# Reordering the vector-table transpose and copy among the last token tiles of the opening RMS norm

A Trainium2 kernel in raw Bass, reviewed for correctness before it was run.

## The reference

~~~python
import jax, jax.numpy as jnp
from jax import lax
import numpy as np
D_MODEL = 1024
BATCH = 1
SEQ = 512
DEPTH = 1
CHUNK = 64
Q_BLOCK = 128
N_BRANCH = 3
ATTN_HEADS = 8
ATTN_HEAD_DIM = 64
ATTN_WIDTH = ATTN_HEADS * ATTN_HEAD_DIM
POOL_WINDOWS = (2, 4, 8, 16)
POOL_GROUPS = 4
POOL_WIDTH = 512
POOL_GROUP_DIM = POOL_WIDTH // POOL_GROUPS
CONV_WIDTH = 512
CONV_K = 3
FFN_HIDDEN = -(-(8 * D_MODEL) // (3 * 256)) * 256
RMS_EPS = 1e-6
NEG_INF = -1e30
IN_SPLITS = (ATTN_WIDTH, ATTN_WIDTH, ATTN_WIDTH, ATTN_HEADS, POOL_WIDTH,
             CONV_WIDTH, CONV_WIDTH, CONV_WIDTH, N_BRANCH * D_MODEL)
IN_COLS = sum(IN_SPLITS)
IN_SPLIT_POINTS = tuple(int(p) for p in np.cumsum(IN_SPLITS)[:-1])
kernel_name = "hybrid_fox_pool_shortconv_gated_block"
def rms_norm(x, g):
    xf = x.astype(jnp.float32)
    y = xf * lax.rsqrt(jnp.mean(xf * xf, axis=-1, keepdims=True) + RMS_EPS)
    return (y * g.astype(jnp.float32)).astype(x.dtype)
def forgetting_attention(q, k, v, f_logit, b_f):
    B, S, H, Dh = q.shape
    log_f = jax.nn.log_sigmoid((f_logit + b_f).astype(jnp.float32))
    F = jnp.cumsum(log_f, axis=1)
    F_k = F.transpose(0, 2, 1)
    nblk = S // Q_BLOCK
    q_blocks = q.reshape(B, nblk, Q_BLOCK, H, Dh).swapaxes(0, 1)
    F_q_blocks = F.reshape(B, nblk, Q_BLOCK, H).swapaxes(0, 1)
    q_pos_blocks = jnp.arange(S, dtype=jnp.int32).reshape(nblk, Q_BLOCK)
    k_pos = jnp.arange(S, dtype=jnp.int32)
    scale = Dh ** -0.5
    def one_block(args):
        q_i, F_q_i, pos_i = args
        logits = jnp.einsum('bqhd,bkhd->bhqk', q_i, k).astype(jnp.float32) * scale
        decay = F_q_i.transpose(0, 2, 1)[..., :, None] - F_k[..., None, :]
        mask = k_pos[None, :] <= pos_i[:, None]
        logits = jnp.where(mask, logits + decay, NEG_INF)
        p = jax.nn.softmax(logits, axis=-1)
        return jnp.einsum('bhqk,bkhd->bqhd', p.astype(v.dtype), v)
    out = lax.map(one_block, (q_blocks, F_q_blocks, q_pos_blocks))
    return out.swapaxes(0, 1).reshape(B, S, H * Dh)
def multiscale_pool(u, pool_w, pool_scale):
    B, S, C = u.shape
    uf = u.astype(jnp.float32)
    c0 = jnp.pad(jnp.cumsum(uf, axis=1), ((0, 0), (1, 0), (0, 0)))
    n_avail = jnp.arange(1, S + 1, dtype=jnp.float32)[:, None]
    outs = []
    for g, w in enumerate(POOL_WINDOWS):
        sl = slice(g * POOL_GROUP_DIM, (g + 1) * POOL_GROUP_DIM)
        cg = c0[..., sl]
        lag = jnp.pad(cg, ((0, 0), (w, 0), (0, 0)))[:, :S + 1]
        mean = (cg - lag)[:, 1:] / jnp.minimum(n_avail, float(w))
        outs.append(mean - uf[..., sl])
    d = jnp.stack(outs, axis=2).astype(u.dtype)
    y = jnp.einsum('bsgc,gcd->bsgd', d, pool_w).reshape(B, S, C)
    return y * pool_scale
def short_gated_conv(v, gate_b, gate_c, conv_w):
    C = v.shape[-1]
    z = gate_c * v
    y = lax.conv_general_dilated(z, conv_w[:, None, :], window_strides=(1,),
                                 padding=[(CONV_K - 1, 0)],
                                 dimension_numbers=('NWC', 'WIO', 'NWC'),
                                 feature_group_count=C)
    return gate_b * y
def setup_inputs(seed: int = 0) -> dict:
    key = jax.random.key(seed)
    ks = jax.random.split(key, 18)
    f32 = jnp.float32
    def nrm(k, shape, fan_in):
        return jax.random.normal(k, shape, f32) * (fan_in ** -0.5)
    return {
        "x": jax.random.normal(ks[0], (BATCH, SEQ, D_MODEL), f32),
        "attn_norm": 1.0 + 0.05 * jax.random.normal(ks[1], (DEPTH, D_MODEL), f32),
        "w_in": nrm(ks[2], (DEPTH, D_MODEL, IN_COLS), D_MODEL),
        "b_forget": jax.random.uniform(ks[3], (DEPTH, ATTN_HEADS), f32, 1.0, 4.0),
        "b_gate": 0.1 * jax.random.normal(ks[4], (DEPTH, N_BRANCH * D_MODEL), f32),
        "w_proj_attn": nrm(ks[5], (DEPTH, ATTN_WIDTH, D_MODEL), ATTN_WIDTH),
        "pool_w": nrm(ks[6], (DEPTH, POOL_GROUPS, POOL_GROUP_DIM, POOL_GROUP_DIM), POOL_GROUP_DIM),
        "pool_scale": 1.0 + 0.1 * jax.random.normal(ks[7], (DEPTH, POOL_WIDTH), f32),
        "w_proj_pool": nrm(ks[8], (DEPTH, POOL_WIDTH, D_MODEL), POOL_WIDTH),
        "conv_w": nrm(ks[9], (DEPTH, CONV_K, CONV_WIDTH), CONV_K),
        "w_proj_conv": nrm(ks[10], (DEPTH, CONV_WIDTH, D_MODEL), CONV_WIDTH),
        "w_out": nrm(ks[11], (DEPTH, D_MODEL, D_MODEL), D_MODEL),
        "ffn_norm": 1.0 + 0.05 * jax.random.normal(ks[12], (DEPTH, D_MODEL), f32),
        "w_gate_up": nrm(ks[13], (DEPTH, D_MODEL, 2 * FFN_HIDDEN), D_MODEL),
        "w_down": nrm(ks[14], (DEPTH, FFN_HIDDEN, D_MODEL), FFN_HIDDEN),
        "final_norm": 1.0 + 0.05 * jax.random.normal(ks[15], (D_MODEL,), f32),
    }
def reference(x, attn_norm, w_in, b_forget, b_gate, w_proj_attn, pool_w, pool_scale,
              w_proj_pool, conv_w, w_proj_conv, w_out, ffn_norm, w_gate_up, w_down,
              final_norm):
    B, S, D = x.shape
    for l in range(DEPTH):
        h = rms_norm(x, attn_norm[l])
        proj = h @ w_in[l]
        q, k, v, f_logit, u, cv, cb, cc, g = jnp.split(proj, IN_SPLIT_POINTS, axis=-1)
        heads = (B, S, ATTN_HEADS, ATTN_HEAD_DIM)
        y_a = forgetting_attention(q.reshape(heads), k.reshape(heads), v.reshape(heads),
                                   f_logit, b_forget[l]) @ w_proj_attn[l]
        y_b = multiscale_pool(u, pool_w[l], pool_scale[l]) @ w_proj_pool[l]
        y_c = short_gated_conv(cv, cb, cc, conv_w[l]) @ w_proj_conv[l]
        gates = jax.nn.sigmoid(g + b_gate[l]).reshape(B, S, N_BRANCH, D)
        mixed = gates[..., 0, :] * y_a + gates[..., 1, :] * y_b + gates[..., 2, :] * y_c
        x = x + mixed @ w_out[l]
        h = rms_norm(x, ffn_norm[l])
        a, b = jnp.split(h @ w_gate_up[l], 2, axis=-1)
        x = x + (jax.nn.silu(a) * b) @ w_down[l]
    return rms_norm(x, final_norm)
_drawn_inputs = setup_inputs
def setup_inputs(seed=0):
    import zlib
    import numpy as np
    out = dict(_drawn_inputs(seed))
    spreads = {}
    factors = {}
    for name, (base, spread) in spreads.items():
        noise = np.random.default_rng([zlib.crc32(name.encode()), seed]).standard_normal(out[name].shape)
        drawn = base * np.exp(spread * noise) if base else spread * noise
        out[name] = __import__('jax').numpy.asarray(drawn.astype(out[name].dtype))
    for name, factor in factors.items():
        out[name] = (out[name] * factor).astype(out[name].dtype)
    return out
~~~

## The kernel before

This version passed the check below.

Parts that the change does not touch are left out, as marked.

~~~python
from contextlib import ExitStack
import concourse.bass as bass
from concourse import mybir
ALU = mybir.AluOpType
ACT = mybir.ActivationFunctionType
F32 = mybir.dt.float32
F32R = mybir.dt.float32r
I32 = mybir.dt.int32
AX_X = mybir.AxisListType.X
P = 128
SLOTS = 3
UB = 8
EPS = 1e-6
NEG_INF = -1e30
STAGES = [("norm", 1, 0), ("front", 1, 5), ("pair", 4, 6), ("mix", 1, 6), ("rounds", 1, 90),
          ("out", 1, 8),
          ("ffn_first", 1, 2), ("ffn_head", 1, 6), ("turns", 1, 105),
          ("ffn_last", 1, 6), ("down", 1, 77)]
ROUNDS = [(0, 2)] + [(i, br) for i in range(1, 4) for br in range(3)]
PER_ROUND = 9
PARTS, LOADS = PER_ROUND * len(ROUNDS), 3 * len(ROUNDS)
LATER = ("out", "ffn_first", "ffn_head", "turns")
TURNS = range(4, 19)
PER_TURN = 7
TURN_LOADS = 2 * len(TURNS)
LAST_STAGES = ("ffn_last", "down")
RAISED = {
# ... lines 28 to 73 left out
def hybrid_block(nc, x, attn_norm, w_in, b_forget, b_gate, w_proj_attn, pool_w, pool_scale,
# ... lines 75 to 77 left out
    S, D = x.shape
    H = b_forget.shape[1]
    AW = w_proj_attn.shape[1]
    HD = AW // H
    FH = w_down.shape[1]
    TB, DB, WB, FB = S // P, D // P, AW // P, FH // P
    POOL_WINDOWS = (2, 4, 8, 16)
    PAD = max(POOL_WINDOWS)
    SCALE = float(HD) ** -0.5
# ... lines 87 to 89 left out
    COL_Q, COL_K, COL_V, COL_F = 0, AW, 2 * AW, 3 * AW
    COL_U = COL_F + H
    COL_CV, COL_CB, COL_CC = COL_U + AW, COL_U + 2 * AW, COL_U + 3 * AW
    COL_G = COL_U + 4 * AW
    V_ATTN, V_FFN, V_GATE = 0, DB, 2 * DB
    V_SCALE = V_GATE + 3 * DB
    V_CONV = V_SCALE + WB
    N_VECS = V_CONV + conv_k * WB
    with ExitStack() as ctx:
        def sb(name, shape, dt=F32):
            return ctx.enter_context(nc.sbuf_tensor(name, shape, dt))
        def sem(name):
            return ctx.enter_context(nc.semaphore(name))
# ... lines 103 to 111 left out
        OPERANDS_AT = 16512
        COLS = (DB + FB) * 2 * S + S
# ... lines 114 to 120 left out
        TAIL = 2 * DB * S + 6 * WB * S + 2 * DB * S
# ... lines 122 to 127 left out
        WIDE_AT = 2 * DB * S + 3 * 9 * 2 * P
        wide = nc.alloc_sbuf_tensor_at("wide", [P, DB * S], F32, offset=OPERANDS_AT + 4 * WIDE_AT)
        x2_kept = nc.dram_tensor("x2_kept", [S, D], F32, kind="Internal").ap()
# ... lines 131 to 145 left out
        H_HI, H_LO = opnd(0, DB)
        BR = [opnd(2 * DB * S + 2 * WB * S * b, WB) for b in range(3)]
# ... lines 148 to 150 left out
        VV = [T0 + 8 * S, T0 + 9 * S]
        PT_AT = [0, 4 * P, 7 * P, 9 * P]
        PT_COLS = 11 * P
        PT = [(T0 + 10 * S + 2 * PT_COLS * a, T0 + 10 * S + 2 * PT_COLS * a + PT_COLS)
              for a in range(2)]
        DF = [(PT[0][0] + S * j, PT[0][0] + S * (j + 1)) for j in (0, 2)]
        PW_HI, PW_LO = PT[0][0] + 4 * S, PT[0][0] + 5 * S
        MX_HI, MX_LO = opnd(T0, DB)
        HID = 2 * DB * S
        VECS_AT = S - P
        POOL_MAP = ((5, 1, 1), (6, 1, 1), (7, 1, 1), (5, 2, 2))
# ... lines 162 to 209 left out
        VT, CV, CB, CY, PV_LO, PV = 0, 1, 2, 3, 4, 5
        HALF = D // 2
        ACC = 4
        PARTS_AT, ROUNDS_AT = stage_of("rounds")[0], stage_of("rounds")[0] % SLOTS
        B11, B21, PRJ_A, T2, T1, T3, B22, PRJ_B, T4 = range(PER_ROUND)
        SUM2, SUM3, SUM4, SUM1 = range(4)
        TRIO = ((0, 1, 2), (4, 5, 6))
        YIELDS = (3, 7)
# ... lines 218 to 229 left out
        PLACES = 8
        FOURTH = 2
        TURNS_AT, TURN_SLOT = stage_of("turns")[0], stage_of("turns")[0] % SLOTS
        F11, F21, F2, F1, F3, F22, F4 = range(PER_TURN)
        TRIO2 = ((4, 5, 6), (7, 0, 1))
        GATES_AT, UPS_AT = (3, 5), (4, 0)
        TILES = {v: TURNS[v - 1] // 2 for v in range(1, len(TURNS)) if TURNS[v - 1] % 2}
        SUMMED = list(TILES.values()) + [0, 1, 9, 10]
# ... lines 238 to 259 left out
        JUNK_OUT, JUNK, FG = 5, 2, 4
# ... lines 261 to 264 left out
        F_LOW, F_CONSTS = 32, 12
        vec_rows = work[0:N_VECS, PAD + 5 * S:PAD + 5 * S + P]
        pw_raw = big_y[:, 0:4 * P]
        L_AT = [0, 3 * P, 6 * P, 9 * P]
        L_COLS = 13 * P
        F_AT = 2 * L_COLS
        f_hi, f_lo = [big_y[r:r + H, F_AT:F_AT + S] for r in (0, F_LOW)]
        RSTD, DIAG = big_y[:, 0:S], big_y[:, S:2 * S]
        TW = 2 * P
        S4_, S2_, S3_, S1_, A11, A21, A12, A22 = 0, 1, 2, 3, 4, 5, 7, 8
        TILE = 9 * TW
        R = FB // 2
        RING = 3 * SLOTS
        NU = stage_of("down")[0]
        U_2, U_3, U_4 = NU + 2 * R, NU + 5 * R, NU + 6 * R
        AB, DB_, FB_, EB = (2, 3), (6, 7), (4, 5), (0, 1)
        N1 = 0
        ROWS4 = [(r,) for r in range(4)] + [(r, r + 1) for r in range(4, R - 1, 2)] + [(R - 1,)]
        LATE, LAST = 5, R - 2
        ROWS3 = [(0,)] + [(r, r + 1) for r in range(1, R, 2)]
        QUARTER = HALF // 2
        PIECES = [[(0, HALF)], [(0, HALF)], [(0, HALF)], [(0, QUARTER), (QUARTER, HALF)]]
        LAST_BANKS = AB
        SS_OUT, SS_DOWN, SS_LAST = 48, 56, 20
        SS_SUM, MINUS_HALF = 26, 60
# ... lines 290 to 295 left out
        banks = [ctx.enter_context(nc.psum_tensor(f"bank{b}", [P, S], F32)) for b in range(8)]
# ... lines 297 to 488 left out
                for at, (row, c) in enumerate(blocks):
                    sp.dma_start(raw[:, s, at * HALF:(at + 1) * HALF],
                                 w_down[row * P:(row + 1) * P, c * HALF:(c + 1) * HALF]
                                 ).then_inc(landed[s], 16)
            for r in range(R):
                sp.wait_ge(w_lo, NU - SLOTS + r + 1 if r < SLOTS else NU + 2 * (r - SLOTS) + 2)
                sp.sem_inc(loads_begun, 1)
                load_down(r, [(2 * r, 1), (2 * r, 0)])
            for r in range(R):
                sp.wait_ge(w_lo, U_2 + 3 * (r - SLOTS) + 3 if r >= SLOTS
                           else NU + 2 * (R + r - SLOTS) + 2)
                sp.sem_inc(loads_begun, 1)
                load_down(R + r, [(2 * r, 0), (2 * r + 1, 0)])
            for q, rows in enumerate(ROWS3):
                if q < SLOTS:
                    sp.wait_ge(w_lo, U_2 + 3 * (R + q - SLOTS) + 3)
                else:
                    sp.wait_ge(w_lo, U_3 + ROWS3[q - SLOTS][-1] + 1)
                    sp.wait_ge(summed, 3 * R + ROWS3[q - SLOTS][-1] + 1)
                sp.sem_inc(loads_begun, 1)
                load_down(2 * R + q, [(2 * r + 1, 1) for r in rows])
            sp.wait_ge(used, U_2 + 6)
            sp.dma_start(final_g, final_norm.rearrange("(a d) -> a d", a=1).to_broadcast([P, D])
                         ).then_inc(final_g_in, 16)
            n = 0
            for t in range(TB):
                for lo, hi in PIECES[t]:
                    n += 1
                    for c, scaled in ((0, out_left), (1, out_right)):
                        sp.wait_ge(scaled, n)
                        sp.dma_start(out[t * P:(t + 1) * P, c * HALF + lo:c * HALF + hi],
                                     sent(t, c)[:, lo:hi]).then_inc(stored, 16)
            sp.wait_ge(stored, 16 * 2 * n)
        @block.gpsimd
        def _(pool):
            nc.gpsimd.memset(ident[:], 0.0).then_inc(consts, 1)
            nc.gpsimd.memset(mask[:], 0.0).then_inc(consts, 1)
            nc.gpsimd.memset(ones[:], 1.0).then_inc(consts, 1)
            pool.wait_ge(consts, 3)
            nc.gpsimd.affine_select(out=ident[:], in_=ident[:], compare_op=ALU.not_equal, fill=1.0,
                                    base=0, pattern=[[-1, P]], channel_multiplier=1
                                    ).then_inc(consts, 1)
            nc.gpsimd.iota(steps16[:], pattern=[[1, PAD]], base=1, channel_multiplier=0
                           ).then_inc(consts, 1)
            diag = mask[:, S - P:S]
            nc.gpsimd.affine_select(out=diag, in_=diag, compare_op=ALU.is_ge, fill=NEG_INF,
                                    base=0, pattern=[[-1, P]], channel_multiplier=1
                                    ).then_inc(consts, 1)
            nc.gpsimd.memset(stat[:, MINUS_HALF:MINUS_HALF + 1], -0.5).then_inc(power, 1)
            pool.wait_ge(power, 1)
            def root(t, var, rstd):
                pool.wait_ge(var, t + 1)
                nc.gpsimd.tensor_tensor(stat[:, 12 + t:13 + t], stat[:, 4 + t:5 + t],
                                        stat[:, MINUS_HALF:MINUS_HALF + 1], ALU.pow
                                        ).then_inc(rstd, 1)
            for t in range(TB):
                root(t, x1_var, x1_rstd)
            begun = 0
            for tiles, first, fill in ((Q2, 0, -1.0), (K2, 2, 1.0)):
                for a in range(2):
                    rows = op(tiles[a])
                    nc.gpsimd.memset(rows.bitcast(F32), 0.0).then_inc(f_consts, 1)
                    begun += 1
                    for r in (first, first + 1):
                        pool.wait_ge(f_consts, begun)
                        nc.gpsimd.affine_select(out=rows, in_=rows.bitcast(F32),
                                                compare_op=ALU.not_equal, fill=fill,
                                                base=-((1 - a) * HD + r), pattern=[[0, S]],
                                                channel_multiplier=1).then_inc(f_consts, 1)
                        begun += 1
            assert begun == F_CONSTS
            pool.wait_ge(f_consts, F_CONSTS)
            pool.wait_ge(vector_tile, count("vector_tile", "front", 0, 2))
            for i in range(WB):
                if i > 0:
                    pool.wait_ge(full[6], count("full6", "pair", i - 1, 2))
                for a in range(2):
                    h, at = 2 * i + a, (1 - a) * HD
                    f_pair = big_y[h:h + F_LOW + 1:F_LOW, F_AT:F_AT + S]
                    pool.dma_start(op(Q2[a], S, slice(at + 2, at + 4)).bitcast(F32), f_pair
                                   ).then_inc(f_in, 16)
                    pool.dma_start(op(K2[a], S, slice(at, at + 2)).bitcast(F32), f_pair
                                   ).then_inc(f_in, 16)
            for t in range(TB):
                root(t, x2_var, x2_rstd)
        @block.tensor
        def _(pe):
            def begin(b, stage, i, k):
                before = count(f"free{b}", stage, i, k - 1)
                if not (isinstance(before, int) and before == 0):
                    pe.wait_ge(free[b], before)
            def product(b, s, blocks, hi, lo, first, last, width=S, ready=None):
                for n, (wb, k) in enumerate(blocks):
                    if ready is not None:
                        ready(k)
                    w = slice(wb * P, (wb + 1) * P)
                    a, z = first and n == 0, last and n == len(blocks) - 1
                    nc.tensor.matmul(banks[b][:, 0:width], whi[:, s, w], op(hi + k * S),
                                     start=a, stop=False)
                    nc.tensor.matmul(banks[b][:, 0:width], whi[:, s, w], op(lo + k * S),
                                     start=False, stop=False)
                    mm = nc.tensor.matmul(banks[b][:, 0:width], wlo[:, s, w], op(hi + k * S),
                                          start=False, stop=z)
                return mm
            def unit_ready(stage, i, j):
                n, s = unit(stage, i, j)
                pe.wait_ge(w_lo, n + 1)
                return s
            def whole(b, stage, i, j, k, hi, lo):
                s = unit_ready(stage, i, j)
                begin(b, stage, i, k)
                mm = product(b, s, [(c, c) for c in range(UB)], hi, lo, True, True)
                mm.then_inc(used, 1)
            pe.wait_ge(consts, 4)
            for t in range(TB):
                if t == TB - 1:
                    pe.wait_ge(const_in, 16 * 6)
                    nc.tensor.transpose(banks[7][:, VECS_AT:VECS_AT + N_VECS], vec_rows,
                                        ident[0:N_VECS, 0:N_VECS]).then_inc(full[7], 1)
                for k in range(DB):
                    if k % 4 == 0 and (t == TB - 1 or k == 0):
                        pe.wait_ge(vector_tile,
                                   count("vector_tile", "norm", 0, t + 1 + k // 4))
                    if t == TB - 1 and k == 7:
                        begin(7, "norm", 0, 2)
                    tr = nc.tensor.transpose(banks[k][:, t * P:(t + 1) * P],
                                             big_y[:, t * D + k * P:t * D + (k + 1) * P], ident[:])
                    if t == TB - 1:
                        tr.then_inc(full[k], 1)
            def h_ready(k):
                if k == 0:
                    pe.wait_ge(first_lo, 1)
                elif k == 4:
                    pe.wait_ge(w_lo, unit("front", 0, 0)[0] + 1)
                wait_free(pe, k, "norm", 0, 1 if k < 7 else 2)
            def pool_map(g):
                pe.wait_ge(op_lo, count("op_lo", "front", 0, g + 1))
                if g == 0:
                    pe.wait_ge(pool_w_lo, 1)
                b, use, _ = POOL_MAP[g]
                begin(b, "front", 0, use)
                w = slice(g * P, (g + 1) * P)
                dh, dl = DF[g % 2]
                nc.tensor.matmul(banks[b][:], op(PW_HI)[:, w], op(dh), start=True, stop=False)
                nc.tensor.matmul(banks[b][:], op(PW_HI)[:, w], op(dl), start=False, stop=False)
                nc.tensor.matmul(banks[b][:], op(PW_LO)[:, w], op(dh), start=False, stop=True
                                 ).then_inc(full[b], 1)
            begin(0, "front", 0, 1)
            product(0, unit("front", 0, 0)[1], [(c, c) for c in range(UB)], H_HI, H_LO, True, True,
                    ready=h_ready).then_inc(used, 1)
            whole(1, "front", 0, 1, 1, H_HI, H_LO)
            whole(2, "front", 0, 2, 1, H_HI, H_LO)
            pool_map(0)
            whole(3, "front", 0, 3, 1, H_HI, H_LO)
            pool_map(1)
            s = unit_ready("front", 0, 4)
            begin(4, "front", 0, 1)
            for k in range(DB):
                w = whi[:, s, k * P:(k + 1) * P]
                nc.tensor.matmul(banks[4][:], w, op(H_HI + k * S), start=(k == 0), stop=False)
                mm = nc.tensor.matmul(banks[4][:], w, op(H_LO + k * S), start=False,
                                      stop=(k == DB - 1))
            mm.then_inc(used, 1)
            pool_map(2)
            pool_map(3)
            with pe.Fori(0, WB) as i:
                whole(0, "pair", i, 0, 1, H_HI, H_LO)
                whole(1, "pair", i, 1, 1, H_HI, H_LO)
                s = unit_ready("pair", i, 2)
                begin(2, "pair", i, 1)
                product(2, s, [(c, c) for c in range(6)], H_HI, H_LO, True, False)
                wait_free(pe, 0, "pair", i, 1)
                wait_free(pe, 1, "pair", i, 1)
                pe.wait_ge(op_hi, count("op_hi", "pair", i, 3))
                pe.wait_ge(f_in, i * 64 + 64)
                for a in range(2):
                    if a == 1:
                        product(2, s, [(6, 6)], H_HI, H_LO, False, False)
                    for b in range(TB):
                        begin(3 + b, "pair", i, a + 1)
                        n = max(b + 1, 2) * P
                        dst = banks[3 + b][:, 0:n]
                        nc.tensor.matmul(dst, op(QS[a] + b * P, P), op(KK[a], n),
                                         start=True, stop=False)
                        nc.tensor.matmul(dst, op(Q2[a] + b * P, P), op(K2[a], n),
                                         start=False, stop=True).then_inc(full[3 + b], 1)
                product(2, s, [(7, 7)], H_HI, H_LO, False, True
                        ).then_inc(used, 1)
                whole(0, "pair", i, 3, 2, H_HI, H_LO)
                wait_free(pe, 2, "pair", i, 1)
                begin(7, "pair", i, 1)
                for t in range(TB):
                    tr = nc.tensor.transpose(banks[7][:, t * P:(t + 1) * P],
                                             wk(VT)[:, t * P:(t + 1) * P], ident[:])
                tr.then_inc(full[7], 1)
                whole(1, "pair", i, 4, 2, H_HI, H_LO)
                def turn_probs(a):
                    pe.wait_ge(probs, count("probs", "pair", i, a + 1))
                    for j in range(TB):
                        begin(3 + j, "pair", i, 3 + a)
                        for b in range(j, TB):
                            at = a * L_COLS + L_AT[b] + j * P
                            tr = nc.tensor.transpose(banks[3 + j][:, b * P:(b + 1) * P],
                                                     big_y[:, at:at + P], ident[:])
                        tr.then_inc(full[3 + j], 1)
                turn_probs(0)
                s = unit_ready("pair", i, 5)
                begin(2, "pair", i, 2)
                product(2, s, [(c, c) for c in range(6)], H_HI, H_LO, True, False)
                turn_probs(1)
                product(2, s, [(c, c) for c in range(6, 8)], H_HI, H_LO, False, True
                        ).then_inc(used, 1)
                for a, b, k in ((0, 7, 2), (1, 3, 5)):
                    wait_free(pe, 7, "pair", i, 1)
                    for j in range(TB):
                        wait_free(pe, 3 + j, "pair", i, 3 + a)
                    begin(b, "pair", i, k)
                    for j in range(TB):
                        first = min(j, TB - 2)
                        dst = banks[b][:, first * P:S]
                        n, at = S - first * P, PT_AT[j]
                        vj = slice(j * P, (j + 1) * P)
                        nc.tensor.matmul(dst, op(VV[a])[:, vj], op(PT[a][0] + at, n),
                                         start=(j == 0), stop=False)
                        mm = nc.tensor.matmul(dst, op(VV[a])[:, vj], op(PT[a][1] + at, n),
                                              start=False, stop=(j == TB - 1))
                    mm.then_inc(full[b], 1)
            def project(j, parts):
                s = unit_ready("mix", 0, j)
                for half, (br, b, k) in enumerate(parts):
                    begin(b, "mix", 0, k)
# ... lines 720 to 729 left out
            TOK = S // 2
# ... lines 731 to 872 left out
            IN_PAIRS = (0, 4, 1, 5, 2, 6, 3, 7)
# ... lines 874 to 991 left out
        def _(act):
# ... lines 993 to 1144 left out
            TOK = S // 2
# ... lines 1146 to 1392 left out
                    second_hi(r - 3)
            for r in range(R):
                u, s = U_2 + 3 * r, (R + r) % SLOTS
                act.wait_ge(summed, R + 2 * r + 1)
                parts_hi(u, raw[:, s, 0:2 * HALF], 2)
                act.wait_ge(summed, R + 2 * r + 2)
                parts_hi(u + 2, chain(r))
                if r < 3:
                    second_hi(R - 3 + r)
                if r >= 3:
                    third_hi(r - 3)
            def left_square(t, adds):
                act.wait_ge(added, adds)
                act.wait_ge(scalar_tile, count("scalar_tile", "down", 0, t))
                tile(wk(JUNK), tok(big_x, t, 0), ACT.Square,
                     accum_out=stat[:, SS_DOWN + t:SS_DOWN + t + 1])
            for q, rows in enumerate(ROWS3):
                s, want = landed_down(2 * R + q)
                act.wait_ge(landed[s], want)
                for at, n in in_one(U_3 + rows[0], len(rows)):
                    parts_hi(U_3 + rows[at], raw[:, s, at * HALF:(at + n) * HALF], n)
                if q < 3:
                    third_hi(R - 3 + q)
            for rows in ROWS4:
                act.wait_ge(summed, 3 * R + rows[-1] + 1)
                for at, n in in_one(U_4 + rows[0], len(rows)):
                    parts_hi(U_4 + rows[at], chain(rows[at], n), n)
                if rows[0] == 6:
                    left_square(0, 9)
                    left_square(1, 10)
            left_square(2, 11)
            left_square(3, 12)
            act.wait_ge(scalar_tile, count("scalar_tile", "down", 0, 4))
            def right_square(t):
                act.wait_ge(x2_done, t + 1)
                if t > 0:
                    act.wait_ge(x2_square, t)
                lo, hi = PIECES[t][0]
                nc.scalar.activation(wk(JUNK, hi - lo), tok(big_x, t, 1)[:, lo:hi], ACT.Square,
                                     accum_out=stat[:, SS_LAST + t:SS_LAST + t + 1]
                                     ).then_inc(x2_square, 1)
            def left_out(t):
                act.wait_ge(x2_rstd, t + 1)
                for lo, hi in PIECES[t]:
                    nc.scalar.activation(sent(t, 0)[:, lo:hi], tok(big_x, t, 0)[:, lo:hi],
                                         ACT.Copy, scale=stat[:, 12 + t:13 + t]
                                         ).then_inc(out_left, 1)
            right_square(0)
            right_square(1)
            left_out(0)
            left_out(1)
            right_square(2)
            left_out(2)
            right_square(3)
            left_out(3)
        @block.vector
        def _(dve):
            where = {}
            def enter(stage, i=0):
                if where:
                    leave()
                where.update(stage=stage, i=i, steps=0)
            def leave():
                want = RAISED["vector_step"].get(where["stage"], 0)
                assert where["steps"] == want, (where, want)
            def step(ins):
                where["steps"] += 1
                ins.then_inc(vector_step, 1)
                dve.wait_ge(vector_step, count("vector_step", where["stage"], where["i"],
                                               where["steps"]))
            def split_lo(stage, i, j):
                n, s = unit(stage, i, j)
                dve.wait_ge(w_hi, n + 1)
                nc.vector.tensor_tensor(wlo[:, s, :], raw[:, s, :], whi[:, s, :].bitcast(F32),
                                        ALU.subtract).then_inc(w_lo, 1)
            def operand_lo(stage, i, k, hi, lo, src, scale=None, bank=None):
                dve.wait_ge(op_hi, count("op_hi", stage, i, k))
                if scale is None:
                    ins = nc.vector.tensor_tensor(lo, src, hi.bitcast(F32), ALU.subtract)
                else:
                    ins = nc.vector.scalar_tensor_tensor(out=lo, in0=src, scalar=scale,
                                                         in1=hi.bitcast(F32), op0=ALU.mult,
                                                         op1=ALU.subtract)
                ins.then_inc(op_lo if bank is None else free[bank], 1)
            def newton(rstd, var, tmp, out):
                step(nc.vector.tensor_tensor(tmp, var, rstd, ALU.mult))
                step(nc.vector.tensor_tensor(tmp, tmp, rstd, ALU.mult))
                step(nc.vector.tensor_scalar(tmp, tmp, -0.5, 1.5, ALU.mult, ALU.add))
                return nc.vector.tensor_tensor(out, tmp, rstd, ALU.mult)
            enter("norm")
            dve.wait_ge(consts, 5)
            step(nc.vector.tensor_copy(recip16[:], steps16[:]))
            step(nc.vector.reciprocal(recip16[:], recip16[:]))
            for g, w in enumerate(POOL_WINDOWS):
                step(nc.vector.tensor_scalar(inv16[:, g, :], recip16[:], 1.0 / w, None, ALU.max))
            step(nc.vector.memset(cum[:, 0:PAD], 0.0))
            def mean_square(t):
                dve.wait_ge(scalar_tile, count("scalar_tile", "norm", 0, t + 1))
                nc.vector.tensor_scalar(stat[:, 4 + t:5 + t], stat[:, t:t + 1], 1.0 / D, EPS,
                                        ALU.mult, ALU.add).then_inc(x1_var, 1)
            def normed(t, lo, hi):
                dve.wait_ge(x1_rstd, t + 1)
                nc.vector.tensor_scalar(big_y[:, t * D + lo:t * D + hi],
                                        big_x[:, t * D + lo:t * D + hi],
                                        stat[:, 12 + t:13 + t], None, ALU.mult
                                        ).then_inc(vector_tile, 1)
            def first_low(lo, hi, ready, done):
                dve.wait_ge(*ready)
                nc.vector.tensor_tensor(wlo[:, 0, lo:hi], raw[:, 0, lo:hi],
                                        whi[:, 0, lo:hi].bitcast(F32), ALU.subtract
                                        ).then_inc(done, 1)
            for t in range(TB - 1):
                mean_square(t)
                normed(t, 0, D)
            mean_square(TB - 1)
            wait_full(dve, 7, "norm", 0, 1)
            nc.vector.tensor_copy(vecs[:], banks[7][:, VECS_AT:VECS_AT + N_VECS]
                                  ).then_inc(free[7], 1)
            wait_free(dve, 7, "norm", 0, 1)
            normed(TB - 1, 0, HALF)
            normed(TB - 1, HALF, D)
            first_low(0, HALF, (first_hi, 1), first_lo)
            for k in range(DB):
                operand_lo("norm", 0, k + 1, op(H_HI + k * S), op(H_LO + k * S), banks[k][:],
                           vecs[:, V_ATTN + k:V_ATTN + k + 1], k)
                if k == 2:
                    first_low(HALF, D, (w_hi, unit("front", 0, 0)[0] + 1), w_lo)
            split_lo("front", 0, 1)
            split_lo("front", 0, 2)
            enter("front")
            def pool_diff(g):
                w, bank = POOL_WINDOWS[g], g
                if g > 0:
                    dve.wait_ge(op_lo, count("op_lo", "front", 0, g))
                wait_unit(dve, "front", 0, g)
                step(nc.vector.tensor_tensor_scan(cum[:, PAD:], ones[:], banks[bank][:], 0.0,
                                                  ALU.mult, ALU.add))
                step(nc.vector.tensor_tensor(diff, cum[:, PAD:], cum[:, PAD - w:PAD + S - w],
                                             ALU.subtract))
                step(nc.vector.tensor_tensor(edge[:], diff[:, 0:PAD], inv16[:, g, :], ALU.mult))
                step(nc.vector.scalar_tensor_tensor(out=diff, in0=diff, scalar=1.0 / w,
                                                    in1=banks[bank][:], op0=ALU.mult,
                                                    op1=ALU.subtract))
                nc.vector.tensor_tensor(diff[:, 0:PAD], edge[:], banks[bank][:, 0:PAD],
                                        ALU.subtract).then_inc(free[bank], 1)
            def diff_lo(g, k):
                operand_lo("front", 0, k, op(DF[g % 2][0]), op(DF[g % 2][1]), diff)
            def pool_lo(g, k):
                b = POOL_MAP[g][0]
                operand_lo("front", 0, k, op(BR[1][0] + g * S), op(BR[1][1] + g * S), banks[b][:],
                           vecs[:, V_SCALE + g:V_SCALE + g + 1], b)
            pool_diff(0)
            diff_lo(0, 1)
            dve.wait_ge(pool_w_hi, 1)
            nc.vector.tensor_tensor(op(PW_LO), pw_raw, op(PW_HI).bitcast(F32), ALU.subtract
                                    ).then_inc(pool_w_lo, 1)
            split_lo("front", 0, 3)
            pool_diff(1)
            n, s = unit("front", 0, 4)
            dve.wait_ge(w_hi, n + 1)
            blocks = [w[:, s, :].rearrange("p (k c) -> p k c", c=P) for w in (whi, raw)]
            nc.vector.tensor_tensor(blocks[0][:, :, F_LOW:F_LOW + H], blocks[1][:, :, 0:H],
                                    blocks[0][:, :, 0:H].bitcast(F32), ALU.subtract
                                    ).then_inc(w_lo, 1)
            diff_lo(1, 2)
            pool_diff(2)
            split_lo("front", 0, 5)
            pool_lo(0, 3)
            diff_lo(2, 4)
            pool_diff(3)
            pool_lo(1, 5)
            diff_lo(3, 6)
            dve.wait_ge(scalar_tile, count("scalar_tile", "front", 0, 1))
            nc.vector.scalar_tensor_tensor(out=fz, in0=banks[4][0:H, :], scalar=bias_f[:, 0:1],
                                           in1=fe, op0=ALU.add, op1=ALU.add).then_inc(free[4], 1)
            wait_free(dve, 4, "front", 0, 1)
            nc.vector.scalar_tensor_tensor(out=fe, in0=fz, scalar=-1.0, in1=fz, op0=ALU.mult,
                                           op1=ALU.max).then_inc(vector_tile, 1)
            split_lo("front", 0, 6)
            pool_lo(2, 7)
            split_lo("front", 0, 7)
            dve.wait_ge(scalar_tile, count("scalar_tile", "front", 0, 3))
            step(nc.vector.scalar_tensor_tensor(out=fz, in0=fz, scalar=0.0, in1=fe, op0=ALU.min,
                                                op1=ALU.subtract))
            step(nc.vector.tensor_tensor_scan(fe, ones[0:H, :], fz, 0.0, ALU.mult, ALU.add))
            step(nc.vector.tensor_copy(f_hi.bitcast(F32R), fe))
            nc.vector.tensor_tensor(f_lo.bitcast(F32R), fe, f_hi, ALU.subtract
                                    ).then_inc(vector_tile, 1)
            pool_lo(3, 8)
            dve.wait_ge(f_consts, F_CONSTS)
            for a in range(2):
                for half in PT[a]:
                    zeros = op(half + PT_AT[TB - 1], P).bitcast(F32)
                    step(nc.vector.memset(zeros, 0.0))
            with dve.Fori(0, WB) as i:
                enter("pair", i)
                dve.wait_ge(op_hi, count("op_hi", "pair", i, 1))
                for a in range(2):
                    rows = half_rows(a)
                    ins = nc.vector.scalar_tensor_tensor(
                        out=op(QS[a], S, half_rows(1 - a)), in0=banks[0][rows, :], scalar=SCALE,
                        in1=op(QS[a], S, rows).bitcast(F32), op0=ALU.mult, op1=ALU.subtract)
                ins.then_inc(free[0], 1)
                split_lo("pair", i, 3)
                dve.wait_ge(op_hi, count("op_hi", "pair", i, 2))
                for a in range(2):
                    rows = half_rows(a)
                    ins = nc.vector.tensor_tensor(op(K2[a], S, rows), banks[1][rows, :],
                                                  op(KK[a], S, rows).bitcast(F32), ALU.subtract)
                ins.then_inc(free[1], 1)
                split_lo("pair", i, 4)
                for a in range(2):
                    lg = big_y[:, a * L_COLS:(a + 1) * L_COLS]
                    for b in range(TB):
                        n = (b + 1) * P
                        wait_full(dve, 3 + b, "pair", i, a + 1)
                        nc.vector.tensor_tensor(lg[:, L_AT[b]:L_AT[b] + n], banks[3 + b][:, 0:n],
                                                mask[:, S - n:S], ALU.add).then_inc(free[3 + b], 1)
                    for b in range(TB):
                        wait_free(dve, 3 + b, "pair", i, a + 1)
                    for b in range(TB):
                        step(nc.vector.tensor_reduce(
                            stat[:, 32 + 4 * a + b:33 + 4 * a + b],
                            lg[:, L_AT[b]:L_AT[b] + (b + 1) * P], AX_X, ALU.max))
                    nc.vector.tensor_scalar(stat[:, 16 + 4 * a:20 + 4 * a],
                                            stat[:, 32 + 4 * a:36 + 4 * a], -1.0, None, ALU.mult
                                            ).then_inc(row_max, 1)
                for a in range(2):
                    dve.wait_ge(exp_done, count("exp_done", "pair", i, a + 1))
                    step(nc.vector.reciprocal(stat[:, 40 + 4 * a:44 + 4 * a],
                                              stat[:, 24 + 4 * a:28 + 4 * a]))
                    for b in range(TB):
                        at = a * L_COLS + L_AT[b]
                        lg = big_y[:, at:at + (b + 1) * P]
                        ins = nc.vector.tensor_scalar(lg, lg, stat[:, 40 + 4 * a + b:41 + 4 * a + b],
                                                      None, ALU.mult)
# ... lines 1629 to 1672 left out
            TOK = S // 2
# ... lines 1674 to 2270 left out
_INS = ["x", "attn_norm", "w_in", "b_forget", "b_gate", "w_proj_attn", "pool_w", "pool_scale",
        "w_proj_pool", "conv_w", "w_proj_conv", "w_out", "ffn_norm", "w_gate_up", "w_down",
        "final_norm"]
def kernel(**inputs):
# ... lines 2275 to 2280 left out
    for name in _INS:
        a = _np.ascontiguousarray(inputs[name])
        arrays[f"in_{name}_dram"] = a
        args.append(nc.dram_tensor(f"in_{name}_dram", a.shape, _mybir.dt.from_np(a.dtype),
                                   kind="ExternalInput").ap())
    shape = inputs["x"].shape
    args.append(nc.dram_tensor("out_0_dram", shape, F32, kind="ExternalOutput").ap())
# ... lines 2288 to 2291 left out
~~~

## The change

The small parameter vectors (norm gains, gate biases, pool scales, conv taps) are loaded as rows, turned on TensorE into a spare corner of bank 7, and copied by VectorE into `vecs`. This version issues that transpose one token tile earlier. It also places the copy between the two halves of the last tile's normalisation. TensorE can then start on the first half of the last tile sooner, and bank 7's corner should be free by the time the last transpose needs it.

~~~diff
--- before.py
+++ after.py
@@ -600,9 +600,9 @@
                 mm = product(b, s, [(c, c) for c in range(UB)], hi, lo, True, True)
                 mm.then_inc(used, 1)
             pe.wait_ge(consts, 4)
             for t in range(TB):
-                if t == TB - 1:
+                if t == TB - 2:
                     pe.wait_ge(const_in, 16 * 6)
                     nc.tensor.transpose(banks[7][:, VECS_AT:VECS_AT + N_VECS], vec_rows,
                                         ident[0:N_VECS, 0:N_VECS]).then_inc(full[7], 1)
                 for k in range(DB):
@@ -1504,14 +1504,14 @@
             for t in range(TB - 1):
                 mean_square(t)
                 normed(t, 0, D)
             mean_square(TB - 1)
+            normed(TB - 1, 0, HALF)
             wait_full(dve, 7, "norm", 0, 1)
             nc.vector.tensor_copy(vecs[:], banks[7][:, VECS_AT:VECS_AT + N_VECS]
                                   ).then_inc(free[7], 1)
+            normed(TB - 1, HALF, D)
             wait_free(dve, 7, "norm", 0, 1)
-            normed(TB - 1, 0, HALF)
-            normed(TB - 1, HALF, D)
             first_low(0, HALF, (first_hi, 1), first_lo)
             for k in range(DB):
                 operand_lo("norm", 0, k + 1, op(H_HI + k * S), op(H_LO + k * S), banks[k][:],
                            vecs[:, V_ATTN + k:V_ATTN + k + 1], k)
~~~

## The check

The check is the build for the chip, then a run in the instruction-level simulator with its race detector on. The run must end, and the outputs must be finite and agree with the reference within bounds. The ways it can end:

A. it passes
B. a data race: two accesses to the same memory (SBUF, PSUM or DRAM) that nothing orders, a PSUM bank conflict among them
C. a semaphore race: a wait that different increments can meet, or an increment or clear that is not ordered with a wait and can change what the wait sees
D. deadlock or hang: instructions wait on each other for ever, whether the build finds the cycle, the simulator stops, or the run times out
E. NaN or inf turns up in an output or on the way
F. wrong values: finite, but they differ from the reference by more than the check allows
G. a read of memory that was never written or still holds another tile's data, or an access out of bounds
H. the build refuses the kernel: no space, an operand or instruction that the hardware rules do not allow, or a check of the builder such as low-precision accumulation
I. the chip stops the program with an error

## The review, before the run

**Sizes.** `TB` = 4, `DB` = 8 and `WB` = 4, so `N_VECS` = 44 + 12 = 56 and `VECS_AT` = 384. The vector transpose therefore fills bank 7, columns 384:440. Token tile t of block k goes to bank k, columns 128t to 128t+128.

**Bank 7 (least trusted).** In the old order the vector transpose was issued at t = 3. All earlier token writes to bank 7 (t = 0, 1, 2 with k = 7) preceded it in TensorE's in-order stream. The only later one, t = 3 with k = 7, sits behind `begin(7, "norm", 0, 2)`, which waits for the copy's `free[7]`.

In the new order it is issued at t = 2, before that tile's eight transposes. One of them, k = 7, writes `banks[7][:, 256:384]`. The guard is still `if t == TB - 1 and k == 7`, so this write waits for nothing from the copy.

VectorE needs `full[7]` >= 1 to run `nc.vector.tensor_copy(vecs[:], banks[7][:, VECS_AT:VECS_AT + N_VECS])`. That increment is attached to the vector transpose, which precedes the t = 2, k = 7 write.

Other possible edges:
- TensorE's only `vector_tile` wait at t = 2 is for 3, raised by `normed(2, 0, D)`, before the copy.
- VectorE's added predecessor `normed(TB - 1, 0, HALF)` waits for `x1_rstd` >= 4. That comes from GpSimd after `mean_square(3)`, which waits on ScalarE's squares. Nothing visible there depends on TensorE's t = 2 transposes.
- The next TensorE wait, `vector_tile` 4 at t = 3, k = 0, comes after the write in question.

So a TensorE write and a VectorE read of bank 7, on the same partitions, are unordered. The bytes are disjoint (256:384 against 384:440), so the values survive. The Trainium skill's PSUM page says such a pair collides per bank and quadrant even at disjoint columns, and that software must guard by bank.

In time the two are close. After `normed(2)`, VectorE has a one-column op, a GpSimd power and a 512-column multiply before the copy. TensorE has seven transposes before k = 7. A detector that goes by ordering reports this; one that goes only by bytes, or only by simulated overlap, might not.

**Overwrite of the vector corner.** The t = 3, k = 7 write to 384:512 still waits for `free[7]` >= 1. Safe.

**Written bits.** Each token transpose already shares a bank with earlier ones whose data is read later, and that passed. No accumulation crosses them.

**Counts.** `full[7]` still rises twice in this stage, at the vector transpose and at t = 3, k = 7. The second is behind `free[7]` and cannot satisfy the first wait. `vector_tile` still rises five times in the same order: three whole tiles, then two halves. TensorE's waits at t = 3 are for 4 and 5. Safe.

**Deadlock.** The copy needs only the vector transpose and the first half. The first half needs nothing from TensorE. TensorE at t = 3, k = 4 needs the second half, which follows the copy on VectorE. No cycle is visible. Waiting for `const_in` 96 one tile earlier can only stall TensorE.

**`vecs` reads.** `wait_free(dve, 7, "norm", 0, 1)` still precedes `first_low` and every `operand_lo` that uses `vecs`. Safe.

**SBUF.** `vec_rows` is read under the same `const_in` wait. `big_y` halves are still guarded by `vector_tile`. `stat[:, 15:16]` is guarded by `x1_rstd`. Safe.

**Numerics and build.** Shapes, dtypes and instructions are unchanged.

Chances: A 25%, B 67%, C 1%, D 2%, E 1%, F 2%, G 1%, H 0.5%, I 0.5%.

Forecast: B.

## The result

The version failed with a data race.

~~~text
PsumBankConflict: PSUM bank conflict (core 0): DVE READ(bank7) and the earlier PE WRITE(bank7) both use PSUM bank 7, partitions 0-31, and nothing orders them: the earlier instruction is PE instruction #25 and engine DVE is only synchronized with PE instructions through #17. Two engines may not access one 2048-byte PSUM bank within the same 32-partition quadrant at the same time, reads included and whether or not their bytes overlap (here partitions 0-127 on PE and 0-127 on DVE): the bank is one single-ported RAM per partition and the hardware does not arbitrate. On trn2 the NEFF runs to completion and NRT reports TRAINIUM_NC_ERROR_TYPE_PSUM_COLLISION (NRT_EXEC_COMPLETED_WITH_ERR, code 1004), a colliding read can return corrupted data and a colliding Activation or DVE write is mostly dropped; measured for every pairing of a PE write, an Activation read or write and a DVE read or write in one block, clean across quadrants and across banks. Order the two with a semaphore wait, or put them on different banks. (neuron-cc's scheduler fences such pairs, in a pass concourse does not run; Tile serializes the accesses to each PSUM bank.)
Prior Instruction I-853 :  PE Matmult out=[dt.float32@bank7_set+256:[[512, 128], [1, 128]]] in=[dt.float32@ident_set:[[128, 128], [1, 128]], dt.float32@big_y_set+2944:[[4096, 128], [1, 128]]] start_tensor_calc=True stop_tensor_calc=True is_transpose=True tile_size=(128, 128) tile_position=(0, 0) 
Current Instruction I-6952 : DVE TensorCopy wait:S[full7]>=1 out=[dt.float32@vecs_set:[[56, 128], [1, 56]]] in=[dt.float32@bank7_set+384:[[512, 128], [1, 56]]]  update:S[free7]++1
~~~

## The repair

A later version passed the same check. Against the failing version:

~~~diff
--- before.py
+++ after.py
@@ -594,33 +594,36 @@
                 n, s = unit(stage, i, j)
                 pe.wait_ge(w_lo, n + 1)
                 return s
             def whole(b, stage, i, j, k, hi, lo):
                 s = unit_ready(stage, i, j)
                 begin(b, stage, i, k)
                 mm = product(b, s, [(c, c) for c in range(UB)], hi, lo, True, True)
                 mm.then_inc(used, 1)
             pe.wait_ge(consts, 4)
+            def turn(t, k):
+                tr = nc.tensor.transpose(banks[k][:, t * P:(t + 1) * P],
+                                         big_y[:, t * D + k * P:t * D + (k + 1) * P], ident[:])
+                if t == TB - 1:
+                    tr.then_inc(full[k], 1)
             for t in range(TB):
                 if t == TB - 2:
                     pe.wait_ge(const_in, 16 * 6)
                     nc.tensor.transpose(banks[7][:, VECS_AT:VECS_AT + N_VECS], vec_rows,
                                         ident[0:N_VECS, 0:N_VECS]).then_inc(full[7], 1)
-                for k in range(DB):
-                    if k % 4 == 0 and (t == TB - 1 or k == 0):
-                        pe.wait_ge(vector_tile,
-                                   count("vector_tile", "norm", 0, t + 1 + k // 4))
-                    if t == TB - 1 and k == 7:
-                        begin(7, "norm", 0, 2)
-                    tr = nc.tensor.transpose(banks[k][:, t * P:(t + 1) * P],
-                                             big_y[:, t * D + k * P:t * D + (k + 1) * P], ident[:])
-                    if t == TB - 1:
-                        tr.then_inc(full[k], 1)
+                pe.wait_ge(vector_tile, count("vector_tile", "norm", 0, t + 1))
+                for k in range(DB if t < TB - 2 else DB - 1 if t == TB - 2 else DB // 2):
+                    turn(t, k)
+            begin(7, "norm", 0, 2)
+            turn(TB - 2, 7)
+            pe.wait_ge(vector_tile, count("vector_tile", "norm", 0, TB + 1))
+            for k in range(DB // 2, DB):
+                turn(TB - 1, k)
             def h_ready(k):
                 if k == 0:
                     pe.wait_ge(first_lo, 1)
                 elif k == 4:
                     pe.wait_ge(w_lo, unit("front", 0, 0)[0] + 1)
                 wait_free(pe, k, "norm", 0, 1 if k < 7 else 2)
             def pool_map(g):
                 pe.wait_ge(op_lo, count("op_lo", "front", 0, g + 1))
                 if g == 0:
~~~

## Which parts matter

Each of these was run through the same check:

- only the part of the repair at lines 603 to 603 (from `for t in range(TB):`) of the failing version: failed with a data race, as before

## Why

The cause is the pairing of a moved line with a guard that did not move. The failing version issues the vector-table transpose under `if t == TB - 2:`. In this loop, the only TensorE wait for bank 7's copy is still under `if t == TB - 1 and k == 7:`.

With `TB` = 4 and `DB` = 8, count TensorE's transposes. Tiles 0 and 1 give 8 + 8 = 16, and the vector transpose is the 17th. Tile 2 then gives the 18th to the 25th, and the 25th is k = 7, which writes bank 7.

The tool's numbers fit this count: "PE instruction #25" against "only synchronized with PE instructions through #17". The operands confirm it independently. The prior instruction writes `bank7_set+256`, which is 2 × 128, and reads `big_y_set+2944`, which is 2 × 1024 + 7 × 128. That is t = 2, k = 7.

VectorE's `nc.vector.tensor_copy(vecs[:], banks[7][:, VECS_AT:VECS_AT + N_VECS])` runs after `wait_full(dve, 7, "norm", 0, 1)`, printed as `wait:S[full7]>=1`. That increment hangs on the vector transpose, so it orders the copy after TensorE's instructions through #17 only.

In the other direction, TensorE's tile 2 waits for `vector_tile` 3. `normed(2, 0, D)` raises that before the copy. Nothing makes #25 wait for `free[7]`, and nothing makes the copy wait for #25.

The write covers columns 256:384 and the read covers 384:440. They share no bytes, but they share the bank on all partitions.

Before the change the vector transpose was issued at t = 3. The token writes of tiles 0 to 2 to bank 7 lay ahead of it in TensorE's order, so `full[7]` covered them. The single later write was the guarded one. Moving the producer one tile earlier put one unguarded write between the producer and the guard.

In the repair, tile 2's loop stops at `DB - 1` blocks and tile 3's first loop at `DB // 2`. Then come `begin(7, "norm", 0, 2)` and only after it `turn(TB - 2, 7)`. The wait is met by the copy's `.then_inc(free[7], 1)`, so the write follows the read's completion. This is a real ordering, a cure and not a silencing of the check.

No deadlock arises. The copy needs the vector transpose and `normed(TB - 1, 0, HALF)`, and both are independent of the held write. `turn(TB - 1, 7)` is now covered by the same wait, earlier in TensorE's order, and still carries the only `full[7]` increment among the token transposes.

The helper `turn` is packaging. The run with only the part at line 603 failed as before, which agrees: by the diff, that part defines the helper and issues no instruction. The rewritten `vector_tile` waits ask for the same values as before, 1 to 5. The VectorE reordering is kept by the repair, as is `t == TB - 2`, so neither has to be undone.

A smaller repair would make the guard fire at `t == TB - 2 and k == 7` (not run). It would hold TensorE at tile 2 until the copy, whereas the repair lets half of tile 3 go first.

The runs do not test the `turn(TB - 2, 7)` part alone. They also do not show whether the two accesses overlapped in time: the message rests on missing order. The TensorE edit without the VectorE reordering was not run either. By the code it lacks the same order.

## On a chip

It could do harm: the Trainium skill's page on the Partial Sum Buffer reports that a TensorE write overlapping a VectorE read in one bank and quadrant raises a collision error, even at disjoint columns, and that colliding readers mostly get wrong data. Here that data would be `vecs`, which holds the norm gains, gate biases, pool scales and conv taps. Whether the two would meet in time on a chip is not shown.

## The review in hindsight

The forecast was right, and so was the cause. The deciding step was to compare the moved transpose with the guard left behind: "The guard is still `if t == TB - 1 and k == 7`, so this write waits for nothing from the copy." The review also closed the other possible edges, and named the exact write that the tool later printed.

One step is really wrong: "The bytes are disjoint (256:384 against 384:440), so the values survive." Disjoint bytes rule out an overwrite, but not damage from a collision. The page that the review cites in the same paragraph says colliding reads return wrong data even at disjoint columns, and the tool message says a colliding read can return corrupted data.

The rough timing of VectorE against TensorE decided nothing, since the tool judged by order.

## What to carry to other kernels

When an instruction that fills a corner of a PSUM bank is moved earlier, list every write to that bank that now falls between it and the wait protecting its reader. Each of them from another engine than the reader's, in a quadrant that the reader reads, must be ordered against that read, even at other columns, because the conflict is per bank and 32-partition quadrant. Of the producing engine's instructions, a wait on the producer's semaphore covers none issued after that increment, so check that the guard still stands ahead of the first of those writes, and that the reader it waits for needs nothing issued behind it.
